# A change to a kernel

A Trainium2 kernel in raw Bass. Each change is traced through the code before it is run; then its result is given, and at the end why.

## The inputs

From the reference program:

~~~python
D_MODEL = 2048
BATCH = 1
SEQ = 256
DEPTH = 1
CHUNK = 64
Q_BLOCK = 128
MEM_LEN = 256
EPS = 1e-6
CONV_WIDTH = 1024
SHORT_CONV_K = 3
DIFF_HEADS = 8
DIFF_QK_DIM = 64
DIFF_V_DIM = 2 * DIFF_QK_DIM
DIFF_QK_WIDTH = DIFF_HEADS * 2 * DIFF_QK_DIM
DIFF_WIDTH = DIFF_HEADS * DIFF_V_DIM
CROSS_HEADS = 4
CROSS_HEAD_DIM = 256
CROSS_WIDTH = CROSS_HEADS * CROSS_HEAD_DIM
N_BRANCH = 3
D_FF = 5632
FFN_CONV_K = 3
IN_SPLITS = (CONV_WIDTH, CONV_WIDTH, CONV_WIDTH, DIFF_QK_WIDTH, DIFF_QK_WIDTH, DIFF_WIDTH, CROSS_WIDTH)
IN_WIDTH = sum(IN_SPLITS)
IN_OFFSETS = tuple(int(o) for o in np.cumsum(IN_SPLITS)[:-1])
kernel_name = "hybrid_gated_conv_diffattn_memxattn_block"
_drawn_inputs = setup_inputs
def setup_inputs(seed: int = 0) -> dict:
    key = jax.random.key(seed)
    ks = jax.random.split(key, 26)
    def nrm(k, shape, scale):
        return jax.random.normal(k, shape, jnp.float32) * scale
    def gain(k, shape):
        return 1.0 + 0.05 * jax.random.normal(k, shape, jnp.float32)
    L, D = DEPTH, D_MODEL
    return {
        "x": nrm(ks[0], (BATCH, SEQ, D), 1.0),
        "mem": nrm(ks[1], (BATCH, MEM_LEN, D), 1.0),
        "g_mix_pre": gain(ks[2], (L, D)),
        "w_in": nrm(ks[3], (L, D, IN_WIDTH), D ** -0.5),
        "w_gate": nrm(ks[4], (L, D, N_BRANCH * D), D ** -0.5),
        "b_gate": nrm(ks[5], (L, N_BRANCH * D), 0.02),
        "conv_w": nrm(ks[6], (L, SHORT_CONV_K, CONV_WIDTH), SHORT_CONV_K ** -0.5),
        "w_conv_out": nrm(ks[7], (L, CONV_WIDTH, D), CONV_WIDTH ** -0.5),
        "lambda_q1": nrm(ks[8], (L, DIFF_QK_DIM), 0.1),
        "lambda_k1": nrm(ks[9], (L, DIFF_QK_DIM), 0.1),
        "lambda_q2": nrm(ks[10], (L, DIFF_QK_DIM), 0.1),
        "lambda_k2": nrm(ks[11], (L, DIFF_QK_DIM), 0.1),
        "g_diff_sub": gain(ks[12], (L, DIFF_V_DIM)),
        "w_diff_out": nrm(ks[13], (L, DIFF_WIDTH, D), DIFF_WIDTH ** -0.5),
        "g_mem": gain(ks[14], (L, D)),
        "w_mem_kv": nrm(ks[15], (L, D, 2 * CROSS_WIDTH), D ** -0.5),
        "w_cross_out": nrm(ks[16], (L, CROSS_WIDTH, D), CROSS_WIDTH ** -0.5),
        "w_o": nrm(ks[17], (L, D, D), D ** -0.5),
        "g_mix_post": gain(ks[18], (L, D)),
        "g_ffn_pre": gain(ks[19], (L, D)),
        "w_up": nrm(ks[20], (L, D, 2 * D_FF), D ** -0.5),
        "ffn_conv_w": nrm(ks[21], (L, FFN_CONV_K, 2 * D_FF), FFN_CONV_K ** -0.5),
        "w_down": nrm(ks[22], (L, D_FF, D), D_FF ** -0.5),
        "g_ffn_post": gain(ks[23], (L, D)),
    }
def setup_inputs(seed=0):
    import zlib
    import numpy as np
    out = dict(_drawn_inputs(seed))
    spreads = {}
    factors = {'b_gate': 8.0, 'lambda_k1': 8.0, 'lambda_q2': 8.0, 'g_mem': 8.0}
    for name, (base, spread) in spreads.items():
        noise = np.random.default_rng([zlib.crc32(name.encode()), seed]).standard_normal(out[name].shape)
        drawn = base * np.exp(spread * noise) if base else spread * noise
        out[name] = __import__('jax').numpy.asarray(drawn.astype(out[name].dtype))
    for name, factor in factors.items():
        out[name] = (out[name] * factor).astype(out[name].dtype)
    return out
~~~

## The kernel

This version passes the check below. Parts that the changes do not touch are left out, as marked.

~~~python
from contextlib import ExitStack
import concourse.bass as bass
from concourse import mybir
F32 = mybir.dt.float32
F32R = mybir.dt.float32r
ALU = mybir.AluOpType
ACT = mybir.ActivationFunctionType
AX = mybir.AxisListType
P = 128
NT = 2
TOK = NT * P
CW = 512
# ... lines 13 to 21 left out
def build_block_kernel(nc, x, mem, g_mix_pre, w_in, w_gate, b_gate, conv_w, w_conv_out,
# ... lines 23 to 28 left out
    CROSS = w_cross_out.shape[1]
    DIFF = w_diff_out.shape[1]
    DH, DQK = 8, 64
    CH, CHD = 4, CROSS // 4
    DK = D // P
    HK = CONV // P
# ... lines 35 to 47 left out
    CROSS_STEP = 7
# ... lines 49 to 65 left out
    with ExitStack() as ctx:
        def sem(name):
            return ctx.enter_context(nc.semaphore(name))
# ... lines 69 to 73 left out
        RD = RB + 32 * K
        RC = RD + 76 * K
        ctx.enter_context(nc.sbuf_tensor("arena", [P, (RC + 16 * K) // 4], F32))
# ... lines 77 to 149 left out
        y_cross_hi = at("y_cross_hi", RD + 36 * K, [P, HK, TOK], F32R)
        y_cross_lo = at("y_cross_lo", RD + 44 * K, [P, HK, TOK], F32R)
# ... lines 152 to 199 left out
        PS = ctx.enter_context(nc.psum_tensor("PS", [P, 8, CW], F32))
        ACC = [PS[:, 0:2, :], PS[:, 2:4, :]]
        MID_T = [PS[:, 4 + p % 4, :].rearrange("p (b t) -> p b t", t=P) for p in range(len(MID))]
        TURN = PS[:, 4:6, :].rearrange("p b (c t) -> p (b c) t", t=TOK)
        SCORE = PS[:, 6:8, :]
        SCORE_T = PS[:, 6:8, :].rearrange("p b (c t) -> p (b c) t", t=TOK)
# ... lines 206 to 233 left out
        x_scores, x_top, x_exp, x_norm, x_inv = (sem(n) for n in ("x_scores", "x_top", "x_exp", "x_norm", "x_inv"))
        x_pT, x_pT_in, x_oT, x_hi, x_lo, x_max = (sem(n) for n in ("x_pT", "x_pT_in", "x_oT", "x_hi", "x_lo", "x_max"))
# ... lines 236 to 263 left out
        def _(sp):
# ... lines 265 to 327 left out
            for c, (name, half) in enumerate(proj):
                for i in range(CB):
# ... lines 330 to 346 left out
                    if 0 <= c - 1 - CROSS_STEP < CH and i in (4, 5):
                        move_cross(c - 1 - CROSS_STEP, i - 2)
# ... lines 349 to 444 left out
        def _(pool):
# ... lines 446 to 474 left out
            pool.wait_ge(x_lo, CH)
# ... lines 476 to 489 left out
        def _(act):
# ... lines 491 to 495 left out
            def split(n, i, landed=None, inc=1):
# ... lines 497 to 499 left out
                nc.scalar.activation(w_hi[i % RING][:], raw[i % RING][:], ACT.Copy).then_inc(hi_ready, inc)
            def prepare(G, g, src, gains, dst, blocks=range(BPC)):
# ... lines 502 to 505 left out
                for b in blocks:
                    last = nc.scalar.activation(dst[:, BPC * g + b, :], src[:, b, :], ACT.Copy,
# ... lines 508 to 514 left out
            def evacuate(c, n_end, dst, scale):
                act.wait_ge(block_done, n_end)
                for t in range(NT):
                    last = nc.scalar.activation(dst[:, t, :], ACC[c % 2][:, t, :], ACT.Copy, scale=scale[:, t:t + 1])
                last.then_inc(evacuated[c % 2], 1)
            def after_projection(c):
# ... lines 521 to 535 left out
                elif name != "cv":
# ... lines 537 to 539 left out
                    act.wait_ge(block_done, n_end)
                    for t in range(NT):
                        last = nc.scalar.activation(proj_stage[:, :, :, t, :], ACC[c % 2][:, t, :].rearrange("p (b m n) -> p m b n", b=BPC, n=SQ),
                                                    ACT.Copy, scale=scale[:, t:t + 1])
                    last.then_inc(evacuated[c % 2], 1)
            def first_tap(k, dst, taps):
                act.wait_ge(turned_done, k + 1)
                for b in range(BPC):
                    last = nc.scalar.activation(dst[:, b, :], proj_ch[:, b, :], ACT.Copy, scale=taps[b])
                last.then_inc(tap0, 1)
            def cross_exp(h):
                act.wait_ge(x_top, h + 1)
                for t in range(NT):
                    last = nc.scalar.activation(p_cross[:, t, :], PS[:, 6, t * TOK:(t + 1) * TOK], ACT.Exp,
                                                bias=neg_top[:, 0, t:t + 1], scale=CHD ** -0.5,
                                                accum_out=psum_e[:, 0, t:t + 1])
                last.then_inc(x_exp, 1)
            def move_cross(h, a):
                for m in range(P // SQ):
                    act.dma_start(p_moved[SQ * m:SQ * (m + 1), a, :, :].rearrange("p q n -> p (q n)"),
                                  p_stage[SQ * a:SQ * (a + 1), m, :, :].rearrange("p q n -> p (q n)")).then_inc(x_pT_in, 16)
            act.wait_ge(const_ready, 1)
            prepare(0, 0, TURN, gmem_v, memT_hi, range(KB))
            for c, (name, half) in enumerate(proj):
                for i in range(CB):
                    if c == 0 and i == 1:
                        prepare(0, 0, TURN, gmem_v, memT_hi, range(KB, BPC))
                    if c or i:
                        split(c * CB, i)
                    if i == 3 and c:
                        after_projection(c - 1)
                    if c == 0 and i in (1, 3, 5):
                        g = (i + 1) // 2
                        prepare(g, g, (TURN, SCORE_T)[g % 2], gmem_v, memT_hi)
                    if c == 0 and i >= 6:
                        row_squares(i - 6, mem_sb, sq_mem, i - 6)
                    if c * CB + i in X_COPY:
                        g = X_COPY.index(c * CB + i)
                        act.wait_ge(x_in[g], 16)
                        if g >= 2:
                            act.wait_ge(x_moved_in[g % 2], MOVED * (g // 2))
                        for t in range(NT):
                            last = nc.scalar.activation(x_stage[g % 2][:, :, :, t, :],
                                                        x_sb[:, t, g * CW:(g + 1) * CW].rearrange("p (b m n) -> p m b n", b=BPC, n=SQ), ACT.Copy)
                        last.then_inc(x_copied, 1)
                    if c * CB + i - 7 in X_COPY:
                        g = X_COPY.index(c * CB + i - 7)
                        if g == 0:
                            act.wait_ge(const_ready, 3)
                        prepare(NCH + g, g, x_turned, g_pre_v, hT_hi)
                    if c == 1 and i in (4, 5):
                        if i == 4:
                            for g in range(NCH):
                                act.wait_ge(x_in[g], 16)
                        row_squares(i - 2, x_sb, sq_x, i - 4)
                    if c == 1 and i == 6:
                        act.wait_ge(lam_dot, 1)
                        nc.scalar.activation(lam_exp[:], lam_dots[:], ACT.Exp).then_inc(lam_e, 1)
                    if i == 3 and c >= 2 and proj[c - 2][0] == "cv":
                        hp = proj[c - 2][1]
                        first_tap(TI[proj[c - 2]], convT[:, BPC * hp:BPC * (hp + 1), :],
                                  [taps_v[:, 2 * HK + BPC * hp + b:2 * HK + BPC * hp + b + 1] for b in range(BPC)])
                    if i == 4 and c >= 2 and proj[c - 2][0] == "cb":
                        hp = proj[c - 2][1]
                        act.wait_ge(turned_read, CONVS.index(proj[c - 2]) + 1)
                        nc.scalar.activation(y_conv_hi[:, BPC * hp:BPC * (hp + 1), :], y_tmp[:], ACT.Copy).then_inc(yconv_hi, 1)
                    h = c - CROSS_STEP
                    if 0 <= h < CH:
                        if i == 4:
                            cross_exp(h)
                        if i == 7:
                            act.wait_ge(x_norm, h + 1)
                            if h:
                                act.wait_ge(x_pT, h)
                            move_cross(h, 0)
                    h = c - CROSS_STEP - 1
# ... lines 616 to 625 stand in the diff
            def branch_step(r, j, jp):
                q = NCH * r + j
                n = N_BR + SB * q
                for i in range(SB):
                    split(n, i)
                    if i == 3 and isinstance(q, int) and q == 0:
                        after_projection(NP - 1)
                    if i == 10 and r == 2 and jp is not None:
                        merge_hi(jp, merge_turned[:])
                    first = isinstance(j, int) and j == 0
                    if i == 0 and not (first and r == 0) and (first or r < 2):
                        act.wait_ge(d_o, q)
                        for t in range(NT):
                            last = nc.scalar.activation(p_diff[:, t, 0:P], PS[:, 5, t * P:(t + 1) * P], ACT.Square,
                                                        accum_out=sq_o[:, t:t + 1])
                        last.then_inc(d_sq, 1)
                    if isinstance(j, int) and (r, j, i) in ((1, 1, 9), (2, 0, 8)):
                        act.wait_ge(d_oT, r)
                        nc.scalar.activation(y_diff_hi[:, NCH * (r - 1):NCH * r, :], o_turned[:], ACT.Copy,
                                             scale=g_sub[:, 0:1]).then_inc(d_hi, 1)
                    if r < 2 and i in (7, 8):
                        if i == 7:
                            act.wait_ge(d_a, q + 1)
                            if not isinstance(q, int):
                                act.sem_inc(act_pace, 1)
                            if not (isinstance(q, int) and q == 0):
                                act.wait_ge(d_aT, q)
                                if not isinstance(q, int):
                                    act.sem_inc(act_pace, 1)
                        a = i - 7
                        for m in range(P // SQ):
                            act.dma_start(a_moved[SQ * m:SQ * (m + 1), a, :, :].rearrange("p q n -> p (q n)"),
                                          a_stage[SQ * a:SQ * (a + 1), m, :, :].rearrange("p q n -> p (q n)")).then_inc(d_a_in, 16)
                    if r < 2:
                        if i == 4:
                            act.wait_ge(d_top, q + 1)
                            for t, (s0, s1) in enumerate(((0, P), (P, 3 * P))):
                                for m in range(2):
                                    last = nc.scalar.activation(p_diff[:, m, s0:s1], SCORE[:, m, s0:s1], ACT.Exp,
                                                                bias=neg_top[:, t, m:m + 1], scale=DQK ** -0.5,
                                                                accum_out=psum_e[:, t, m:m + 1])
                            last.then_inc(d_exp, 1)
                    if i == 11:
                        act.wait_ge(evacuated[0], E_BR + q + 1)
                        act.wait_ge(evacuated[1], E_BR + q)
                        nc.scalar.activation(gate_tanh[:], gate_pre[:], ACT.Tanh, scale=0.5).then_inc(gate_ready, 1)
            for r in range(3):
                branch_step(r, 0, None)
                if r == 1:
                    branch_step(r, 1, 0)
                with act.Fori(1 + (r == 1), NCH) as j:
                    branch_step(r, j, j - 1)
            def mix_squares(c):
                act.wait_ge(block_done, N_O + CB * (c + 1))
                for t in range(NT):
                    if c or t:
                        act.wait_ge(mix_sq, NT * c + t)
                    nc.scalar.activation(junk[:], ACC[c % 2][:, t, :], ACT.Square,
                                         accum_out=sq_part[:, t, c:c + 1]).then_inc(mix_sq, 1)
            def split_kept(n, i, fresh=False):
                act.wait_ge(raw_in[i % RING], 4 * n + 16 * (i // RING + 1))
                if not (fresh and i < RING):
                    act.wait_ge(block_done, n + i - 2 * RING + 1)
                nc.scalar.activation(kept_hi[i][:], raw[i % RING][:], ACT.Copy).then_inc(hi_ready, 1)
            for c in range(NCH):
                for i in range(CB):
                    if c < NCH - 1:
                        split(N_O + CB * c, i)
                    else:
                        split_kept(N_O + CB * c, i, True)
                    if i == (5 if c == NCH - 1 else 3) and c:
                        mix_squares(c - 1)
                    if i == 5 and c == 0:
                        merge_hi(NCH - 1, TURN)
            def last_squares(t):
                if t == 0:
# ... lines 702 to 710 left out
            def middle_hi(p):
                t, g = MID[p]
                act.wait_ge(mid_turned, p + 1)
                for b in range(BPC):
                    k = BPC * g + b
                    last = nc.scalar.activation(h2_hi[:, k, t * P:(t + 1) * P], MID_T[p][:, b, :], ACT.Copy, scale=g_ffn_v[:, k:k + 1])
# ... lines 717 to 736 left out
            def up_evacuate(j, half):
# ... lines 738 to 742 left out
                for t in range(NT):
                    last = nc.scalar.activation(up_stage[half][:, :, :, t, :], ACC[half][:, t, :].rearrange("p (b m n) -> p m b n", b=BPC, n=SQ),
                                                ACT.Copy, scale=r_h2[:, t:t + 1])
                last.then_inc(up_out, 1)
            def up_first_tap(j, half, dst):
# ... lines 748 to 750 left out
                for b in range(BPC):
                    last = nc.scalar.activation(dst(j, b), turned_ch[:, b, :], ACT.Copy,
# ... lines 753 to 764 left out
            def value_done(j, i):
                if i == 3:
                    up_first_tap(j, 1, value_block)
                if i == 7:
# ... lines 769 to 771 left out
                    nc.scalar.activation(act_hi[:, bass.ds(BPC * j, BPC), :], value_slot(j), ACT.Copy).then_inc(act_hi_done, 1)
# ... lines 773 to 789 left out
            def down_squares(jp):
                act.wait_ge(block_done, N_DN + DBV * (jp + 1))
                for t in range(NT):
                    act.wait_ge(down_sq, AHEAD + NT * jp + t)
                    nc.scalar.activation(down_junk[:], PS[:, bass.ds(NT * jp + t, 1), :].rearrange("p a n -> p (a n)"), ACT.Square,
# ... lines 795 to 807 left out
            for t in range(NT):
# ... lines 809 to 813 left out
                nc.scalar.activation(down_junk[:], PS[:, NT * (NCH - 1) + t, :], ACT.Square,
                                     accum_out=sq_part2[:, t, NCH - 1:NCH]).then_inc(down_sq, 1)
        @block.vector
        def _(dve):
            def split(n, i, inc=1):
                dve.wait_ge(hi_ready, n + i + 1)
                nc.vector.tensor_tensor(w_lo[i % RING][:], raw[i % RING][:], w_hi[i % RING][:].bitcast(F32),
                                        ALU.subtract).then_inc(lo_ready, inc)
            def prepare(G, g, src, gains, hi, lo, blocks=range(BPC)):
                for b in blocks:
# ... lines 824 to 826 left out
                    last = nc.vector.scalar_tensor_tensor(out=lo[:, kb, :], in0=src[:, b, :], scalar=gains[:, kb:kb + 1],
                                                          in1=hi[:, kb, :].bitcast(F32), op0=ALU.mult, op1=ALU.subtract)
# ... lines 829 to 833 left out
            nc.vector.tensor_copy(gmem_v[:], PS[:, 0, 0:DK]).then_inc(const_ready, 1)
# ... lines 835 to 837 left out
            nc.vector.tensor_tensor(w_lo[0][:], raw[0][:], w_hi[0][:].bitcast(F32), ALU.subtract).then_inc(lo_ready, 1)
# ... lines 839 to 841 left out
            def constants():
                dve.wait_ge(const_turned, 2)
                nc.vector.tensor_copy(vecs[:], PS[:, 2, 0:NV]).then_inc(const_ready, 1)
                nc.vector.tensor_copy(up_taps[:], PS[:, 3, 0:6 * FK].rearrange("p (k b) -> p k b", k=3)).then_inc(const_ready, 1)
# ... lines 846 to 872 left out
                                                              scalar=r_x[:, t:t + 1], in1=cc_sb[:, t, w].rearrange("p (m n) -> p m n", n=SQ),
                                                              op0=ALU.mult, op1=ALU.mult)
                last.then_inc(evacuated[c % 2], 1)
            def turn_squares(c):
                name, half = proj[c]
                k = TI[proj[c]]
                dve.wait_ge(proj_in, MOVED * (k + 1))
                if name in ("cv", "cb"):
                    if CONVS.index(proj[c]):
                        dve.wait_ge(turned_read, CONVS.index(proj[c]))
                    dst = proj_turned
                else:
                    dst = {"mk": mkT, "xq": xqT, "dq": qT, "dk": kT}[name]
                    dst = dst[:, half * BPC:(half + 1) * BPC, :].rearrange("p b (t n) -> p (b t) n", t=NT)
                for a in range(P // SQ):
                    last = nc.vector.transpose(dst[:, :, SQ * a:SQ * (a + 1)], proj_moved[:, a, :, :])
                last.then_inc(turned_done, 1)
            def after_projection(c, i):
                name, half = proj[c]
                s = slice(half * BPC, (half + 1) * BPC)
                if i == 2:
                    turn_squares(c)
                if i == 4 and name == "cv":
                    turned_conv(TI[proj[c]], convT[:, s, :], lambda m, b: taps_v[:, m * HK + half * BPC + b:m * HK + half * BPC + b + 1])
                if i == 2 and name == "cb":
                    dve.wait_ge(turned_done, TI[proj[c]] + 1)
                    dve.wait_ge(turned_read, CONVS.index(("cv", 1)) + 1)
                    nc.vector.tensor_tensor(y_tmp[:], proj_ch[:], convT[:, s, :], ALU.mult).then_inc(turned_read, 1)
                if i == 4 and name == "cb":
                    dve.wait_ge(yconv_hi, half + 1)
                    nc.vector.tensor_tensor(y_conv_lo[:, s, :], y_tmp[:], y_conv_hi[:, s, :].bitcast(F32),
                                            ALU.subtract).then_inc(yconv_lo, 1)
            for c, (name, half) in enumerate(proj):
                for i in range(CB):
                    if c or i:
                        split(c * CB, i)
                    if i == 3 and c and proj[c - 1][0] == "cv":
                        evacuate_conv(c - 1)
                    if c >= 2 and proj[c - 2] in TI:
                        after_projection(c - 2, i)
                    if c == 0 and i in (1, 3, 5):
                        g = (i + 1) // 2
                        prepare(g, g, (TURN, SCORE_T)[g % 2], gmem_v, memT_hi, memT_lo)
                    if c == 1 and i == 0:
                        constants()
                    if c * CB + i - 6 in X_COPY:
                        g = X_COPY.index(c * CB + i - 6)
                        dve.wait_ge(x_moved_in[g % 2], MOVED * (g // 2 + 1))
                        for a in range(P // SQ):
                            last = nc.vector.transpose(x_turned.rearrange("p b (t n) -> p (b t) n", t=NT)[:, :, SQ * a:SQ * (a + 1)], x_moved[g % 2][:, a, :, :])
                        last.then_inc(prep_turned, 1)
                    if c * CB + i - 8 in X_COPY:
                        g = X_COPY.index(c * CB + i - 8)
                        prepare(NCH + g, g, x_turned, g_pre_v, hT_hi, hT_lo)
                    if c == 2 and i == 0:
                        dve.wait_ge(lam_e, 1)
                        nc.vector.scalar_tensor_tensor(out=minus_lam[:], in0=lam_exp[:, 1:2], scalar=LAMBDA_INIT, in1=lam_exp[:, 0:1],
                                                       op0=ALU.subtract, op1=ALU.subtract).then_inc(lam_ready, 1)
                    h = c - CROSS_STEP
                    if 0 <= h < CH:
                        if i == 3:
                            dve.wait_ge(x_scores, h + 1)
                            if h:
                                dve.wait_ge(x_exp, h)
                            nc.vector.tensor_reduce(top[:, 0, :], PS[:, 6, :].rearrange("p (t k) -> p t k", t=NT), AX.X,
                                                    ALU.max).then_inc(x_max, 1)
                            dve.wait_ge(x_max, h + 1)
                            nc.vector.tensor_scalar(neg_top[:, 0, :], top[:, 0, :], -CHD ** -0.5, None, ALU.mult).then_inc(x_top, 1)
                        if i == 5:
                            dve.wait_ge(x_exp, h + 1)
                            nc.vector.reciprocal(inv_e[:, 0, :], psum_e[:, 0, :]).then_inc(x_inv, 1)
                            dve.wait_ge(x_inv, h + 1)
                            for t in range(NT):
                                for kb in range(NT):
                                    last = nc.vector.tensor_scalar(p_stage[:, :, NT * t + kb, :],
                                                                   p_cross[:, t, kb * P:(kb + 1) * P].rearrange("p (m n) -> p m n", n=SQ),
                                                                   inv_e[:, 0, t:t + 1], None, ALU.mult)
# ... lines 950 to 956 stand in the diff
                            for t in range(NT):
                                for kb in range(NT):
# ... lines 959 to 968 stand in the diff
                first = r == 0
                for t in range(NT):
                    dst = merged[:, t, bass.ds(jp * CW, CW)] if first else gated[:, t, :]
                    last = nc.vector.scalar_tensor_tensor(out=dst, in0=gate_tanh[:, t, :], scalar=1.0, in1=ACC[1][:, t, :],
                                                          op0=ALU.add, op1=ALU.mult)
                last.then_inc(evacuated[1], 1)
                if not first:
                    dve.wait_ge(evacuated[1], E_BR + q_prev + 1)
                    m = merged[:, :, bass.ds(jp * CW, CW)]
                    if r == 2:
                        dve.wait_ge(turned_done, T_MERGE + jp)
                    if r == 2 and not isinstance(jp, int):
                        for t in range(NT):
                            for b in range(BPC):
                                last = nc.vector.tensor_tensor(merge_stage[:, :, b, t, :],
                                                               merged[:, t, bass.ds(jp * CW + b * P, P)].rearrange("p (m n) -> p m n", n=SQ),
                                                               gated[:, t, b * P:(b + 1) * P].rearrange("p (m n) -> p m n", n=SQ), ALU.add)
                        last.then_inc(gated_sum, 1)
                    else:
                        nc.vector.tensor_tensor(m if r == 1 else stage[:], m, gated[:], ALU.add).then_inc(gated_sum, 1)
                    dve.wait_ge(gated_sum, q_prev - NCH + 1)
            def merge_lo(j, src):
                dve.wait_ge(mix_hi, j + 1)
                nc.vector.scalar_tensor_tensor(out=mixT_lo[:, bass.ds(BPC * j, BPC), :].rearrange("p a t -> p (a t)"),
                                               in0=src.rearrange("p a t -> p (a t)"), scalar=0.5,
                                               in1=mixT_hi[:, bass.ds(BPC * j, BPC), :].bitcast(F32).rearrange("p a t -> p (a t)"),
                                               op0=ALU.mult, op1=ALU.subtract).then_inc(turned_read, 1)
            def branch_step(r, j, rp, jp):
                q = NCH * r + j
                n = N_BR + SB * q
                for i in range(SB):
                    split(n, i)
                    if i == 3 and rp is not None:
                        gate_product(rp, jp, q - 1)
                    if i == 9 and rp == 2:
                        dve.wait_ge(merge_in, MOVED * (jp + 1))
                        for a in range(P // SQ):
                            last = nc.vector.transpose(merge_turned.rearrange("p b (t n) -> p (b t) n", t=NT)[:, :, SQ * a:SQ * (a + 1)], merge_moved[:, a, :, :])
                        last.then_inc(turned_done, 1)
                    if i == 10 and rp == 2:
                        merge_lo(jp, merge_turned[:])
                    if i == 2 and rp is not None and rp < 2:
                        if isinstance(j, int) and (r, j) == (1, 1):
                            dve.wait_ge(d_o_in, MOVED)
                        dve.wait_ge(d_r, q)
                        for t in range(NT):
                            last = nc.vector.tensor_scalar(o_stage[:, :, bass.ds(jp, 1), t, :].rearrange("p m h n -> p m (h n)"),
                                                           PS[:, 5, t * P:(t + 1) * P].rearrange("p (m n) -> p m n", n=SQ),
                                                           r_o[:, t:t + 1], None, ALU.mult)
                        last.then_inc(d_on, 1)
                    if isinstance(j, int):
                        if (r, j, i) in ((1, 1, 6), (2, 0, 7)):
                            dve.wait_ge(d_o_in, MOVED * r)
                            for a in range(P // SQ):
                                last = nc.vector.transpose(o_turned.rearrange("p h (t n) -> p (h t) n", t=NT)[:, :, SQ * a:SQ * (a + 1)], o_moved[:, a, :, :])
                            last.then_inc(d_oT, 1)
                        if (r, j, i) in ((1, 1, 11), (2, 0, 8)):
                            dve.wait_ge(d_hi, r)
                            s = slice(NCH * (r - 1), NCH * r)
                            nc.vector.scalar_tensor_tensor(out=y_diff_lo[:, s, :].rearrange("p a t -> p (a t)"), in0=o_turned.rearrange("p a t -> p (a t)"),
                                                           scalar=g_sub[:, 0:1], in1=y_diff_hi[:, s, :].bitcast(F32).rearrange("p a t -> p (a t)"),
                                                           op0=ALU.mult, op1=ALU.subtract).then_inc(d_lo, 1)
                    if r < 2:
                        if i == 3:
                            dve.wait_ge(d_scores, q + 1)
                            nc.vector.memset(SCORE[0:64, :, 64:128], -1e37)
                            nc.vector.memset(SCORE[0:64, :, 320:384], -1e37).then_inc(d_mask, 1)
                            dve.wait_ge(d_mask, q + 1)
                            nc.vector.tensor_reduce(top[:, 0, :], SCORE[:, :, 0:P], AX.X, ALU.max)
                            nc.vector.tensor_reduce(top[:, 1, :], SCORE[:, :, P:3 * P], AX.X, ALU.max).then_inc(d_max, 1)
                            dve.wait_ge(d_max, q + 1)
                            nc.vector.tensor_scalar(neg_top[:], top[:], -DQK ** -0.5, None, ALU.mult).then_inc(d_top, 1)
                        if i == 5:
                            dve.wait_ge(d_exp, q + 1)
                            nc.vector.reciprocal(inv_e[:], psum_e[:]).then_inc(d_inv, 1)
                            dve.wait_ge(d_inv, 2 * q + 1)
# ... lines 1045 to 1079 left out
            def split_kept(n, i):
                dve.wait_ge(hi_ready, n + i + 1)
                nc.vector.tensor_tensor(kept_lo[i][:], raw[i % RING][:], kept_hi[i][:].bitcast(F32), ALU.subtract).then_inc(lo_ready, 1)
# ... lines 1083 to 1125 left out
            def value_done(j, i):
# ... lines 1127 to 1138 left out
                if i == 7:
                    dve.wait_ge(act_hi_done, j + 1)
                    nc.vector.tensor_tensor(act_lo[:, bass.ds(BPC * j, BPC), :], value_slot(j),
                                            act_hi[:, bass.ds(BPC * j, BPC), :].bitcast(F32), ALU.subtract).then_inc(act_lo_done, 1)
# ... lines 1143 to 1155 left out
            def middle_lo(p):
                t, g = MID[p]
                dve.wait_ge(mid_hi, p + 1)
                for b in range(BPC):
                    k, s = BPC * g + b, slice(t * P, (t + 1) * P)
                    last = nc.vector.scalar_tensor_tensor(out=h2_lo[:, k, s], in0=MID_T[p][:, b, :], scalar=g_ffn_v[:, k:k + 1],
                                                          in1=h2_hi[:, k, s].bitcast(F32), op0=ALU.mult, op1=ALU.subtract)
# ... lines 1163 to 1209 left out
            def down_out(jp):
                dve.wait_ge(down_sq, AHEAD + NT * (jp + 1))
                for t in range(NT):
                    last = nc.vector.tensor_tensor(y_down[:, t, bass.ds(jp * CW, CW)],
                                                   PS[:, bass.ds(NT * jp + t, 1), :].rearrange("p a n -> p (a n)"),
# ... lines 1215 to 1230 left out
            for t in range(NT):
# ... lines 1232 to 1234 left out
                nc.vector.tensor_tensor(y_down[:, t, c], PS[:, NT * (NCH - 1) + t, :], g_last[:, c], ALU.mult).then_inc(down_y, 1)
                dve.wait_ge(rms_ready, 6 + t)
                for g in range(NCH):
                    if g == NCH - 1:
                        dve.wait_ge(down_y, NCH + t)
                    s = slice(g * CW, (g + 1) * CW)
                    nc.vector.scalar_tensor_tensor(out=y_down[:, t, s], in0=y_down[:, t, s], scalar=r_out[:, t:t + 1],
                                                   in1=x_res[:, t, s], op0=ALU.mult, op1=ALU.add).then_inc(out_ready, 1)
        @block.tensor
        def _(pe):
            def multiply(n, i, nblk, hi, lo, acc, inc=1):
                pe.wait_ge(lo_ready, n + i + 1)
                for c in range(KB):
                    k = KB * i + c
                    first, last_k = k == 0, k == KB * nblk - 1
                    for t in range(NT):
                        s = slice(t * P, (t + 1) * P)
                        o = acc(t)
                        a_hi, a_lo, b_hi, b_lo = hi[:, k, s], lo[:, k, s], w_hi[i % RING][:, c, :], w_lo[i % RING][:, c, :]
                        nc.tensor.matmul(o, a_hi, b_hi, start=first, stop=False)
                        nc.tensor.matmul(o, a_hi, b_lo, start=False, stop=False)
                        last = nc.tensor.matmul(o, a_lo, b_hi, start=False, stop=last_k)
                last.then_inc(block_done, inc)
            def warm(count):
                for _ in range(count):
                    nc.tensor.matmul(PS[:, 3, 0:P], ident[:], ident[:], start=True, stop=True)
            def turn(src, dst, signal, blocks=range(BPC)):
                for t in range(NT):
                    for b in blocks:
                        last = nc.tensor.transpose(dst[:, b, t * P:(t + 1) * P], src[:, t, b * P:(b + 1) * P], ident[:])
                last.then_inc(signal, 1)
            pe.wait_ge(ident_ready, 1)
            warm(WARM)
            pe.wait_ge(gmem_in, 16)
            nc.tensor.transpose(PS[:, 0, 0:DK], gmem_rows[0:DK, :], ident[0:DK, 0:DK]).then_inc(const_turned, 1)
            def turn_memory(g):
                if g >= 2:
                    pe.wait_ge(prep_lo, 2 * (g - 1))
                pe.wait_ge(mem_in[g], 16)
                turn(mem_sb[:, :, g * CW:(g + 1) * CW], (TURN, SCORE_T)[g % 2], prep_turned)
            def turn_constants():
                pe.wait_ge(vec_in, 64)
                pe.wait_ge(up_rows_in, 16)
                nc.tensor.transpose(PS[:, 2, 0:NV], vec_rows[0:NV, :], ident[0:NV, 0:NV])
                for k in range(3):
                    last = nc.tensor.transpose(PS[:, 3, k * 2 * FK:(k + 1) * 2 * FK], up_rows[0:2 * FK, k, :], ident[0:2 * FK, 0:2 * FK])
                last.then_inc(const_turned, 1)
            pe.wait_ge(mem_first, 16)
            turn(mem_sb[:, :, 0:CW], TURN, first_turned, range(KB))
            pe.wait_ge(mem_in[0], 16)
            turn(mem_sb[:, :, 0:CW], TURN, prep_turned, range(KB, BPC))
            warm(WARM)
            pe.wait_ge(const_ready, 1)
            for c, (name, half) in enumerate(proj):
                acc = ACC[c % 2]
                if c >= 2:
                    pe.wait_ge(evacuated[c % 2], c // 2)
                elif c == 1:
                    pe.wait_ge(const_ready, 3)
                on_mem = name in ("mk", "mv")
                for i in range(CB):
                    if c == 0 or c == NCH:
                        pe.wait_ge(prep_lo, (0 if c == 0 else 2 * NCH) + i + 1)
                    multiply(c * CB, i, CB, memT_hi if on_mem else hT_hi, memT_lo if on_mem else hT_lo, lambda t: acc[:, t, :])
                    if c == 0 and i in (0, 1, 3):
                        turn_memory((0, 1, 3).index(i) + 1)
                    if c == 0 and i == CB - 1:
                        turn_constants()
                    h = c - CROSS_STEP
                    if 0 <= h < CH:
                        if i == 0:
                            if h:
                                pe.wait_ge(x_exp, h)
                            pe.wait_ge(turned_done, TI[("xq", h // 2)] + 1)
                            for t in range(NT):
                                for kk in range(2):
                                    last = nc.tensor.matmul(PS[:, 6, t * TOK:(t + 1) * TOK], xqT[:, 2 * h + kk, t * P:(t + 1) * P],
# ... lines 1312 to 1318 stand in the diff
                        for db in range(2):
                            for kb in range(NT):
                                v0 = h * CHD + db * P
                                last = nc.tensor.matmul(PS[:, 7, db * TOK:(db + 1) * TOK], mv_tok[:, kb, v0:v0 + P],
                                                        p_crossT[:, kb, :], start=kb == 0, stop=kb == NT - 1)
                        last.then_inc(x_oT, 1)
            def turn_merged(k):
                pe.wait_ge(gated_sum, k - T_MERGE + NCH + 1)
                if not (isinstance(k, int) and k == T_MERGE):
                    pe.wait_ge(turned_read, R_MERGE + k - T_MERGE)
                turn(stage, TURN, turned_done)
            def branch_step(r, j, jp):
                q = NCH * r + j
                n = N_BR + SB * q
                pe.wait_ge(evacuated[0], E_BR + q)
                for i in range(SB):
                    if i < CB:
                        multiply(n, i, CB, hT_hi, hT_lo, lambda t: ACC[0][:, t, :])
                    else:
                        if i == CB:
                            pe.wait_ge(evacuated[1], E_BR + q)
                            pe.wait_ge(*((yconv_lo, 2), (x_lo, CH), (d_lo, 2))[r])
                        y_hi, y_lo = ((y_conv_hi, y_conv_lo), (y_cross_hi, y_cross_lo), (y_diff_hi, y_diff_lo))[r]
                        multiply_out(n, i, y_hi, y_lo)
                    if r < 2:
                        if i == 0:
                            pe.wait_ge(d_qk, q + 1)
                            for m in range(2):
                                s = slice(m * DQK, (m + 1) * DQK)
                                nc.tensor.matmul(PS[:, 6 + m, 0:P], qk_head[s, 0, 0:P], qk_head[s, 1, 0:P], start=True, stop=True)
                                last = nc.tensor.matmul(PS[:, 6 + m, P:3 * P], qk_head[s, 0, P:2 * P], qk_head[s, 1, :], start=True, stop=True)
                            last.then_inc(d_scores, 1)
                        if i == 9:
                            pe.wait_ge(d_aT, q + 1)
                            if isinstance(q, int) and q == 0:
                                pe.wait_ge(evacuated[1], E_BR)
                            v0, v1 = (v_tok[:, kb, bass.ds(q * P, P)] for kb in range(2))
                            nc.tensor.matmul(PS[:, 5, 0:P], a_diffT[:, 0:P], v0, start=True, stop=True)
                            nc.tensor.matmul(PS[:, 5, P:2 * P], a_diffT[:, P:2 * P], v0, start=True, stop=False)
                            nc.tensor.matmul(PS[:, 5, P:2 * P], a_diffT[:, 2 * P:3 * P], v1, start=False, stop=True).then_inc(d_o, 1)
            def multiply_out(n, i, hi, lo):
                pe.wait_ge(lo_ready, n + i + 1)
                for c in range(KB):
                    k = KB * (i - CB) + c
                    for t in range(NT):
                        s = slice(t * P, (t + 1) * P)
                        nc.tensor.matmul(ACC[1][:, t, :], hi[:, k, s], w_hi[i % RING][:, c, :], start=k == 0, stop=False)
                        nc.tensor.matmul(ACC[1][:, t, :], hi[:, k, s], w_lo[i % RING][:, c, :], start=False, stop=False)
                        last = nc.tensor.matmul(ACC[1][:, t, :], lo[:, k, s], w_hi[i % RING][:, c, :], start=False, stop=k == HK - 1)
                last.then_inc(block_done, 1)
            for r in range(3):
                branch_step(r, 0, None)
                if r == 1:
                    branch_step(r, 1, 0)
                with pe.Fori(1 + (r == 1), NCH) as j:
                    branch_step(r, j, j - 1)
            def middle_turn(p):
                t, g = MID[p]
                if p == 0:
                    pe.wait_ge(turned_read, R_MERGE + NCH)
                if p >= 4:
                    pe.wait_ge(mid_lo, p - 3)
                pe.wait_ge(x_new, NCH * t + g + 1)
                for b in range(BPC):
                    c0 = (BPC * g + b) * P
                    last = nc.tensor.transpose(MID_T[p][:, b, :], x_res[:, t, c0:c0 + P], ident[:])
                last.then_inc(mid_turned, 1)
            def by_tile(n, a_hi, a_lo, acc, ready, after):
                for t in range(NT):
                    s = slice(t * P, (t + 1) * P)
                    for i in range(CB):
                        if t == 0:
                            pe.wait_ge(lo_ready, n + i + 1)
                        ready(t, i)
                        for c in range(KB):
                            k = KB * i + c
                            b_hi, b_lo = kept_hi[i][:, c, :], kept_lo[i][:, c, :]
# ... lines 1396 to 1442 left out
            def last_blocks():
                n = N_DN + DBV * (NCH - 1)
                for t in range(NT):
                    o, s = PS[:, NT * (NCH - 1) + t, :], slice(t * P, (t + 1) * P)
# ... lines 1447 to 1465 left out
            down_chunk(0, range(DB), lambda t: PS[:, t, :])
            pe.wait_ge(up_out, 2 * NUP)
            with pe.Fori(1, NCH - 1) as j:
                down_chunk(j, range(DB), lambda t: PS[:, bass.ds(NT * j + t, 1), :].rearrange("p a n -> p (a n)"))
            down_chunk(NCH - 1, range(DB - RING), lambda t: PS[:, NT * (NCH - 1) + t, :])
# ... lines 1471 to 1489 left out
~~~

## The check

Each version is built for the chip and then run in the instruction-level simulator with its race detector on. The run must end, and the outputs must be finite and agree with the reference within bounds. A version can fail by a data race, a semaphore race, a deadlock, NaN or inf, wrong values, a read of memory that it has not written, or a refusal by the build. The simulator fills memory that was never written with NaN and refuses most reads of bytes that still belong to an earlier tile.

## Change 1, to the kernel above

~~~diff
--- before.py
+++ after.py
@@ -616,10 +616,11 @@
                     if 0 <= h < CH:
                         if i == 0:
                             move_cross(h, 1)
-                        if i == 6:
-                            act.wait_ge(x_oT, h + 1)
-                            nc.scalar.activation(y_cross_hi[:, 2 * h:2 * h + 2, :],
-                                                 PS[:, 7, :].rearrange("p (a b) -> p a b", a=2), ACT.Copy).then_inc(x_hi, 1)
+                    h = c - CROSS_STEP - 2
+                    if 0 <= h < CH and i == 1:
+                        act.wait_ge(x_oT, h + 1)
+                        nc.scalar.activation(y_cross_hi[:, 2 * h:2 * h + 2, :],
+                                             PS[:, 7, :].rearrange("p (a b) -> p a b", a=2), ACT.Copy).then_inc(x_hi, 1)
             def merge_hi(j, src):
                 act.wait_ge(turned_done, T_MERGE + j + 1)
                 nc.scalar.activation(mixT_hi[:, bass.ds(BPC * j, BPC), :], src, ACT.Copy, scale=0.5).then_inc(mix_hi, 1)
@@ -950,7 +951,7 @@
                             last.then_inc(x_norm, 1)
                     h = c - CROSS_STEP - 1
                     if 0 <= h < CH:
-                        if i == 4:
+                        if i == 5:
                             dve.wait_ge(x_pT_in, MOVED * (h + 1))
                             if h:
                                 dve.wait_ge(x_oT, h)
@@ -959,10 +960,11 @@
                                     last = nc.vector.transpose(p_crossT[:, kb, t * P:(t + 1) * P].rearrange("p (a n) -> p a n", n=SQ),
                                                                p_moved[:, :, NT * t + kb, :])
                             last.then_inc(x_pT, 1)
-                        if i == 6:
-                            dve.wait_ge(x_hi, h + 1)
-                            nc.vector.tensor_tensor(y_cross_lo[:, 2 * h:2 * h + 2, :], PS[:, 7, :].rearrange("p (a b) -> p a b", a=2),
-                                                    y_cross_hi[:, 2 * h:2 * h + 2, :].bitcast(F32), ALU.subtract).then_inc(x_lo, 1)
+                    h = c - CROSS_STEP - 2
+                    if 0 <= h < CH and i == 1:
+                        dve.wait_ge(x_hi, h + 1)
+                        nc.vector.tensor_tensor(y_cross_lo[:, 2 * h:2 * h + 2, :], PS[:, 7, :].rearrange("p (a b) -> p a b", a=2),
+                                                y_cross_hi[:, 2 * h:2 * h + 2, :].bitcast(F32), ALU.subtract).then_inc(x_lo, 1)
             def gate_product(r, jp, q_prev):
                 dve.wait_ge(block_done, N_BR + SB * (q_prev + 1))
                 dve.wait_ge(gate_ready, q_prev + 1)
@@ -1312,7 +1314,7 @@
                                                             mkT[:, 2 * h + kk, :], start=kk == 0, stop=kk == 1)
                             last.then_inc(x_scores, 1)
                     h = c - CROSS_STEP - 1
-                    if 0 <= h < CH and i == 2:
+                    if 0 <= h < CH and i == 5:
                         pe.wait_ge(x_pT, h + 1)
                         if h:
                             pe.wait_ge(x_lo, h)
~~~

### Trace

1. The diff, hunk by hunk.
 - ACT: the copy of `PS[:, 7, :]` (bank 7) into `y_cross_hi` moves from c = h+8, i = 6 to c = h+9, i = 1; waits `x_oT`, increments `x_hi`.
 - DVE, first part: the transposes `p_moved` to `p_crossT`, with waits on `x_pT_in` and `x_oT` and the increment of `x_pT`, move from i = 4 to i = 5 of c = h+8.
 - DVE, second part: the subtraction into `y_cross_lo` (reads bank 7, waits `x_hi`, increments `x_lo`) moves from c = h+8, i = 6 to c = h+9, i = 1.
 - PE: the product of `mv_tok` and `p_crossT` into bank 7 (waits `x_pT`, `x_lo`, increments `x_oT`) moves from i = 2 to i = 5 of c = h+8.

2. Constants. `raw_in` is awaited at `4 * n + 16 * (i // RING + 1)`, which gives RING = 4. D = 2048 and CW = 512 give NCH = 4, and the i == 7 steps fit CB = 8. The projections number 4 over the memory and 14 over x, so 18. With `CROSS_STEP = 7` the heads use c = 7..10 (scores and part 0 of the move), c = 8..11 (parts 1 to 3 of the move, and the product), and now c = 9..12 (evacuation). All 12 < 18, so no head is dropped, and `pe.wait_ge(*((yconv_lo, 2), (x_lo, CH), ...` can still reach 4.

3. ACT copy. Does the wait on `x_oT` at c = h+9, i = 1 have its producer? Head 0: ACT at c = 9, i = 1 needs `x_oT` 1, which PE gives at c = 8, i = 5, after block 69. ACT's split of block 73 is limited by w_hi reuse to about block 69, which PE has multiplied before its product. Last head: c = 12, i = 1 needs `x_oT` 4 from c = 11, i = 5. No cycle.

4. Bank 7. PE for head 1 at c = 9, i = 5 waits `x_lo` 1; DVE produces it at c = 9, i = 1 after `x_hi` 1 from ACT at c = 9, i = 1. Head 3 waits `x_lo` 3, produced at c = 11, i = 1. Thus ACT reads, then DVE reads, then PE writes, each ordered by a semaphore. The scores use bank 6 only. The branch scores enter bank 7 after c = 17, and the visible projection steps between put nothing there. The bank rule of the Trainium skill's page "PSUM — Partial Sum Buffer" is kept here.

5. `p_crossT`. Does DVE overwrite it while PE reads? For head 1 at c = 9, i = 5, `if h: dve.wait_ge(x_oT, h)` demands `x_oT` 1, the completion of PE's product for head 0. PE then waits `x_pT` 2 before reading. At c = 8, DVE has already split block 69 when it reaches the transposes, so PE can finish multiply i = 5. That closes both reuse and deadlock.

6. `p_moved`. Head 1's ACT move of part 0 is at c = 8, i = 7 and waits `x_pT` 1. DVE signals that at c = 8, i = 5 and needs ACT only through i = 5 plus `move_cross(0, 1)` at i = 0. SP's parts 2 and 3 of head 0 are issued at c = 8, i = 4 and 5; no visible need for a later DVE step. SP's own waits in `move_cross` are left out.

7. DVE neighbours at i = 5. The step now shares c and i with another block. In program order the i = 5 block of `h = c - CROSS_STEP` comes first:
 `dve.wait_ge(x_exp, h + 1)`, reciprocal, `dve.wait_ge(x_inv, h + 1)`, then four `tensor_scalar` writes to `p_stage[:, :, NT * t + kb, :]`, then `x_norm`.
 Only afterwards comes the block of `h = c - CROSS_STEP - 1` with `dve.wait_ge(x_pT_in, MOVED * (h + 1))`.
 Before the change that second wait stood at i = 4, ahead of the i = 5 writes of the same c.

8. What did the old position order? `p_stage` has no head index, so all heads share it. Its readers are the DMAs of `move_cross`, `p_stage[SQ * a:SQ * (a + 1), m, :, :]`, each adding 16 to `x_pT_in`. Run c = 8: ACT issued head 0's part 0 at c = 7, i = 7, and issues part 1 at c = 8, i = 0; SP issues parts 2 and 3 at c = 8, i = 4 and 5. Old DVE: i = 4 waits `x_pT_in` MOVED, so all parts of head 0 have left `p_stage`; i = 5 writes head 1. New DVE: i = 5 writes head 1 first and waits for MOVED second.

9. Could another wait cover it? The writes at c = 8 are behind `x_exp` 2, `x_inv` 2, and earlier `x_max` and `x_top`, `x_scores` 2. `x_exp` 2 comes from ACT's `cross_exp(1)` at i = 4, which waits `x_top` 2 only; `x_scores` 2 comes from PE at c = 8, i = 0, which waits `x_exp` 1 and `turned_done`. None of these waits `x_pT_in` or `x_pT` 1. ACT's part 1 is issued before `cross_exp(1)`, but issue is not completion: the Trainium skill's page "DMA: Bandwidth & Descriptors" says that only the full completion count shows that the transfer is done. The `raw_in` chain concerns SP's loads, and ACT's parts 0 and 1 are not among them.

10. SP's parts. Part 3 of head 0 is issued at SP's i = 5, and DVE's write for head 1 has no wait on it at all. Either the DMA reads head 0's rows before, or after part of head 1's rows have been written. The same holds at c = 9 (head 1 against 2) and c = 10 (head 2 against 3). At c = 11 no norm block remains, so the last head is safe.

11. Weighing. Waits all have producers, so no hang is expected, and the banks are ordered. The unordered pair is DVE's write of `p_stage` for heads 1 to 3 against the move DMAs that read the previous head. It is absent of an ordering on every schedule, and first appears at c = 8, i = 5. Wrong attention weights could follow, but the race detector should report the pair first.

Verdict before the run: it fails with a data race (chance of passing: 4 in 100).

### Result

The version failed with a data race.

~~~text
RaceCondition: Single-core race (core 0)
WRITE(p_stage_134) without proper synchronization with prior op READ(p_stage_134) that updates x_pT_in to 16, but this WRITE only waited on x_pT_in >= 0. The prior op is SDMA packets on HWDGE queue of Activation (qActDynamicHW) engines 0,1,2,3,4,5,6,7,8,9,10,11,12,13,14,15 (#1 on engine 0).
Prior Instruction I-2433 : ACT DMACopy wait:S[x_norm]>=1 out=[dt.float32@p_moved_135_set:[[512, 32], [1, 128]]] in=[dt.float32@p_stage_134_set:[[512, 32], [1, 128]]] queue=qActDynamicHW mode=Copy oob_is_err=True cce_op=AluOpType.bypass single_packet=False ant_dge_precooked=False  update:S[x_pT_in]+=16
Current Instruction I-4417 : DVE TensorScalarPtr wait:S[x_inv]>=2 out=[dt.float32@p_stage_134_set:[[512, 128], [128, 4], [1, 32]]] in=[dt.float32@p_cross_133_set:[[512, 128], [1, 128]], dt.float32@inv_e_86_set:[[4, 128], [1, 1]]] op0=AluOpType.mult reverse0=False op1=AluOpType.bypass reverse1=False apply_transpose=False is_tensor_scalar_addr=False is_scalar_tensor_tensor=False is_tensor_tensor_scan=False negate_second_output=False 
~~~

## Trying a fix

Steps 8 to 10 found it: I-2433 is ACT's move out of `p_stage`, I-4417 the `tensor_scalar` write behind `x_inv` 2, with `x_pT_in` only at 0. A wait for `MOVED * h` before those writes keeps the transposes at i = 5.

~~~diff
--- before.py
+++ after.py
@@ -944,4 +944,6 @@
                             nc.vector.reciprocal(inv_e[:, 0, :], psum_e[:, 0, :]).then_inc(x_inv, 1)
                             dve.wait_ge(x_inv, h + 1)
+                            if h:
+                                dve.wait_ge(x_pT_in, MOVED * h)
                             for t in range(NT):
                                 for kb in range(NT):
~~~

All moves of head h - 1 now complete before head h overwrites `p_stage`. Head h's increments of `x_pT_in` follow `x_norm` h + 1, hence the counted ones, so the later wait for the same count is safe too. Both waits need SP's parts from c = 8, i = 5, as the old i = 4 wait did. A deadlock through SP's left-out lines is unlikely; a second hidden fault remains possible. Chance of passing: 92 in 100.

The patched version passed the check.

The pass confirms that the wait orders each head's `p_stage` writes after the previous head's moves, with the transposes still at i = 5; the patched version was not run on a chip. It cures the fault and gives up no part of the change. At c = 8 to 10 the later wait asks for the same count again; at c = 11 it is still needed. That SP's moves also follow `x_norm` is a guess at left-out lines.

## Why change 1 failed

The deciding rule is from the Trainium skill's page "DMA: Bandwidth & Descriptors": only the full completion count shows that a transfer is done. Before the change, the wait on `x_pT_in` at i = 4 stood ahead of the i = 5 writes in DVE's order, and so protected the one `p_stage` that all heads share. On a chip nothing orders the write behind the reads either, so a late DMA could carry head 1's weights into head 0's `p_moved`; how often was not measured.

The trace in hindsight. The forecast was right. Steps 7 to 10 decided it: the new order inside i = 5, the shared `p_stage`, and no other wait on `x_pT_in`. The pass of the patched version settles, for the simulator, the doubts closed in steps 3 to 5: it keeps the evacuation at c = h+9 and the transposes and the product at i = 5, and neither bank 7, nor `p_crossT`, nor a cycle fails there. Step 2 took RING = 4 and CB = 8 by inference from left-out constants, and step 6 rested on unprinted waits in SP's `move_cross`. Step 10 spoke of SP's part 3; the message names a part issued by ACT, and the same missing wait covers both.

To carry over. When a block that holds a DMA-completion wait is moved later on a queue, check which instructions it used to precede and now follows, and whether any of them writes a buffer those DMAs read, or uses one they write, with no other wait to order it.
